# A change to a kernel

A Trainium2 kernel in Tile for eight cores. Each change is traced through the code before it is run; then its result is given, and at the end why.

## The inputs

From the reference program:

~~~python
D_MODEL = 1024
BATCH = 1
SEQ = 256
DEPTH = 2
CHUNK = 64
Q_BLOCK = 128
MEM_LEN = 256
GMLP_BLOCK = 128
A_GROUPS = 4
A_CH = 128
A_WIDTH = A_GROUPS * A_CH
B_HEADS = 4
B_HEAD_DIM = 128
B_WIDTH = B_HEADS * B_HEAD_DIM
C_HEADS = 4
C_QK_DIM = 64
C_V_DIM = 2 * C_QK_DIM
C_WIDTH = C_HEADS * C_V_DIM
D_GROUPS = 8
D_WIDTH = 512
CONV_W = 3
EVEN_IN = 2 * A_WIDTH + 3 * B_WIDTH + B_HEADS
ODD_IN = 2 * (2 * C_HEADS * C_QK_DIM) + C_WIDTH + 3 * D_WIDTH
EVEN_MIX = A_WIDTH + B_WIDTH
ODD_MIX = C_WIDTH + D_WIDTH
M_HEADS = 4
M_HEAD_DIM = D_MODEL // M_HEADS
D_FF = 2816
N_EXPERTS = 8
TOP_K = 2
D_FF_EXPERT = 3584
REL_BUCKETS = 32
REL_MAX_DIST = 128
EPS = 1e-6
N_EVEN = (DEPTH + 1) // 2
N_ODD = DEPTH // 2
kernel_name = 'hybrid_streaming_encoder_gmlp_fox_diffattn_shortconv_moe'
~~~

The reference program's inputs, by name, type and shape, before any split over the cores:

~~~text
x: bfloat16 [1, 256, 1024]
mem: bfloat16 [1, 256, 1024]
norm_mix: bfloat16 [2, 1024]
norm_mem_q: bfloat16 [2, 1024]
norm_mem_kv: bfloat16 [2, 1024]
norm_ffn: bfloat16 [2, 1024]
norm_final: bfloat16 [1024]
even_w_in: bfloat16 [1, 1024, 2564]
fox_b_f: bfloat16 [1, 4]
gmlp_v_gain: bfloat16 [1, 512]
gmlp_w_s: bfloat16 [1, 4, 128, 128]
gmlp_b_s: bfloat16 [1, 4, 128]
even_w_out: bfloat16 [1, 1024, 1024]
odd_w_in: bfloat16 [1, 1024, 3072]
diff_lambda_q1: bfloat16 [1, 64]
diff_lambda_k1: bfloat16 [1, 64]
diff_lambda_q2: bfloat16 [1, 64]
diff_lambda_k2: bfloat16 [1, 64]
diff_subln_gain: bfloat16 [1, 512]
conv_w: bfloat16 [1, 3, 512]
odd_w_out: bfloat16 [1, 1024, 1024]
rel_bias: bfloat16 [32, 4]
mem_w_q: bfloat16 [2, 1024, 1024]
mem_w_kv: bfloat16 [2, 1024, 2048]
mem_w_o: bfloat16 [2, 1024, 1024]
ffn_w_gate: bfloat16 [1, 1024, 2816]
ffn_w_up: bfloat16 [1, 1024, 2816]
ffn_w_down: bfloat16 [1, 2816, 1024]
router_w: bfloat16 [1, 1024, 8]
moe_w_gate: bfloat16 [1, 8, 1024, 3584]
moe_w_up: bfloat16 [1, 8, 1024, 3584]
moe_w_down: bfloat16 [1, 8, 3584, 1024]
~~~

## The kernel

This version passes the check below.

~~~python
import math
import ml_dtypes
import numpy as np
import concourse.bass as bass
from concourse import mybir
F32 = mybir.dt.float32
BF = mybir.dt.bfloat16
ACT = mybir.ActivationFunctionType
ALU = mybir.AluOpType
AX = mybir.AxisListType
EPS = 1e-6
NEG = -1.0e30
NWARM = 14
WINDOW = 4
LAM_INIT = 0.8 - 0.6 * math.exp(-0.3)
LNEXP = "natural_log_exp_and_others"
GELU = "gelu_apprx_tanh_and_others"
SILU = "silu_and_others"
GROUPS = [list(range(8))]
ALL8 = ("core_a", "core_b", "hbm")
QUAD = ("core_b", "hbm")
def input_shard_spec():
    return {
        "fox_b_f": (None, QUAD),
        "gmlp_v_gain": (None, QUAD),
        "gmlp_w_s": (None, QUAD, None, None),
        "gmlp_b_s": (None, QUAD, None),
        "diff_subln_gain": (None, QUAD),
        "conv_w": (None, None, QUAD),
        "rel_bias": (None, QUAD),
        "mem_w_q": (None, None, QUAD),
        "mem_w_o": (None, QUAD, None),
        "ffn_w_gate": (None, None, ALL8),
        "ffn_w_up": (None, None, ALL8),
        "ffn_w_down": (None, ALL8, None),
        "moe_w_gate": (None, ALL8, None, None),
        "moe_w_up": (None, ALL8, None, None),
        "moe_w_down": (None, ALL8, None, None),
    }
def rel_bucket_np(rel):
    n_half, max_exact = 16, 8
    ret = np.where(rel > 0, n_half, 0)
    n = np.abs(rel)
    nf = np.maximum(n, 1).astype(np.float32)
    large = max_exact + (
        np.log(nf / np.float32(max_exact)) / np.float32(math.log(128 / max_exact)) * np.float32(n_half - max_exact)
    ).astype(np.int32)
    large = np.minimum(large, n_half - 1)
    return ret + np.where(n < max_exact, n, large)
def const_tables():
    bf = ml_dtypes.bfloat16
    i = np.arange(128)
    k = np.arange(256)
    ident = np.eye(128)
    u0 = (i[:, None] <= k[None, :]).astype(np.float32)
    u1 = (128 + i[:, None] <= k[None, :]).astype(np.float32)
    iota = np.broadcast_to(1.0 + k[None, :], (128, 256))
    shared = np.concatenate([ident, u0, u1, iota], axis=1).astype(bf)
    masks = []
    for s in range(2):
        q = s * 128 + i
        causal = np.where(k[None, :] <= q[:, None], 0.0, NEG)
        chunk = np.where(k[None, :] // 64 <= q[:, None] // 64, 0.0, NEG)
        masks.append(np.concatenate([causal, chunk], axis=1))
    masks = np.concatenate(masks, axis=0).astype(bf)
    rel = np.minimum(np.arange(512) - 255, 255)
    onehot = (rel_bucket_np(rel)[None, :] == np.arange(32)[:, None]).astype(bf)
    return shared, masks, onehot
def kernel(tc, ins, outs):
    nc = tc.nc
    V, A, PE, GP, SP = nc.vector, nc.scalar, nc.tensor, nc.gpsimd, nc.sync
    pid = nc.partition_id()
    half = pid // 4
    g = pid % 4
    shared_np, masks_np, onehot_np = const_tables()
    shared_d = nc.inline_tensor(shared_np, name="c_shared")
    masks_d = nc.inline_tensor(masks_np, name="c_masks")
    onehot_d = nc.inline_tensor(onehot_np, name="c_onehot")
    scratch = nc.dram_tensor("skew", [128, 512], BF)
    pools = []
    def pool(**kw):
        p = tc.tile_pool(**kw)
        pools.append(p)
        return p.__enter__()
    cp = pool(name="const", bufs=1)
    wp = pool(name="w", bufs=19)
    fp = pool(name="fold", bufs=10)
    ap = pool(name="act", bufs=1)
    tp = pool(name="tmp", bufs=2)
    t1 = pool(name="tmp1", bufs=1)
    pa = pool(name="psa", bufs=4, space=bass.MemoryType.PSUM)
    pb = pool(name="psb", bufs=2, space=bass.MemoryType.PSUM)
    last_act = [None]
    def table(name):
        if last_act[0] is None:
            last_act[0] = A.preload_act_table_set(name)
            return
        with tc.issue_after(last_act[0].ins):
            last_act[0] = A.preload_act_table_set(name)
    def act(*args, **kw):
        if last_act[0] is None:
            last_act[0] = A.activation(*args, **kw)
        else:
            with tc.issue_after(last_act[0].ins):
                last_act[0] = A.activation(*args, **kw)
    def disjoint(*insts):
        for i, b in enumerate(insts):
            for a in insts[:i]:
                tc.declare_no_dep(b.ins, a.ins, reason="disjoint columns")
    def wslot(shape):
        return wp.tile(shape, BF, name="w", tag="w")
    def fslot(shape):
        return fp.tile(shape, BF, name="fw", tag="fw")
    def bank(shape, dt=F32):
        return pa.tile(shape, dt, name="pa", tag="pa")
    def wide(shape, dt=F32):
        return pb.tile(shape, dt, name="pb", tag="pb")
    rs_in = [cp.tile([128, 8, 256], BF, name=f"rs_in{i}")[:] for i in range(2)]
    for t in rs_in:
        V.memset(t, 0.0)
    issued = []
    behind = mybir.DependencyInfo(mybir.DependencyClass.Sync, mybir.DependencyReason.DATA)
    def load(out, in_):
        d = SP.dma_start(out, in_)
        if windowed[0] and len(issued) >= WINDOW:
            tc.add_manual_dep(d.ins, issued[-WINDOW].ins.name, behind, reason="loads in flight")
        if gate[0] is not None:
            tc.add_manual_dep(d.ins, gate[0].ins.name, behind, reason="loads behind an exchange")
            gate[0] = None
        issued.append(d)
    gate = [None]
    windowed = [True]
    x_sb = wslot([128, 2, 1024])
    for b in range(2):
        load(x_sb[:, b, :], ins["x"][0, b * 128 : (b + 1) * 128, :])
    cst = cp.tile([128, 896], BF, name="cst")
    A.dma_start(cst[:], shared_d[:])
    ident, u0, u1, iota = cst[:, 0:128], cst[:, 128:384], cst[:, 384:640], cst[:, 640:896]
    x_own = ap.tile([32, 1024], BF, name="x_own")
    load(x_own[:], ins["x"][0, bass.ds(pid * 32, 32), :])
    stack = ap.tile([32, 128], BF, name="stack")
    A.dma_start(stack[0:16, :], ins["norm_mix"][:, :].rearrange("l (k p) -> (l k) p", p=128))
    A.dma_start(stack[16:32, :], ins["norm_mem_kv"][:, :].rearrange("l (k p) -> (l k) p", p=128))
    stack2 = ap.tile([45, 128], BF, name="stack2")
    GP.dma_start(stack2[0:16, :], ins["norm_mem_q"][:, :].rearrange("l (k p) -> (l k) p", p=128))
    GP.dma_start(stack2[40:41, :], ins["gmlp_v_gain"][:, :])
    GP.dma_start(stack2[16:32, :], ins["norm_ffn"][:, :].rearrange("l (k p) -> (l k) p", p=128))
    GP.dma_start(stack2[32:40, :], ins["norm_final"][:].rearrange("(k p) -> k p", p=128))
    GP.dma_start(stack2[41:42, :], ins["diff_subln_gain"][:, :])
    GP.dma_start(stack2[42:45, :], ins["conv_w"][0])
    msk = cp.tile([128, 512], BF, name="msk")
    load(msk[:], masks_d[bass.ds(half * 128, 128), :])
    def col_slice(w, off):
        return w.rearrange("(k p) n -> p k n", p=128)[:, :, bass.ds(off, 128)]
    ew = ins["even_w_in"][0]
    w0a, w0b, w0c = wslot([128, 8, 2, 128]), wslot([128, 8, 2, 128]), wslot([128, 8, 128])
    load(w0b[:, :, 0, :], col_slice(ew, 512 + g * 128))
    load(w0a[:, :, 0, :], col_slice(ew, g * 128))
    load(w0c[:], col_slice(ew, 1536 + g * 128))
    load(w0a[:, :, 1, :], col_slice(ew, 1024 + g * 128))
    load(w0b[:, :, 1, :], col_slice(ew, 2048 + g * 128))
    wf = cp.tile([128, 8, 4], BF, name="wf")
    A.dma_start(wf[:], ew.rearrange("(k p) n -> p k n", p=128)[:, :, 2560:2564])
    bf_b = cp.tile([128, 1], BF, name="bf_b")
    A.dma_start(bf_b[:], ins["fox_b_f"][:, :].to_broadcast([128, 1]))
    ws_sb = ap.tile([128, 128], BF, name="ws_sb")
    A.dma_start(ws_sb[:], ins["gmlp_w_s"][0, 0])
    bs_b = cp.tile([128, 128], BF, name="bs_b")
    GP.dma_start(bs_b[:], ins["gmlp_b_s"][0].to_broadcast([128, 128]))
    mem_sb = wslot([128, 2, 1024])
    load(mem_sb[:], ins["mem"][0].rearrange("(b p) d -> p b d", p=128))
    def load_rows(src_of):
        t = wslot([128, 2, 1024])
        for j in range(2):
            load(t[:, j, :], src_of(j))
        return t
    def load_out_w(w):
        return load_rows(lambda j: w[bass.ds(j * 512 + g * 128, 128), :])
    def load_xattn(l):
        wq, wk, wv = wslot([128, 8, 256]), wslot([128, 8, 256]), wslot([128, 8, 256])
        kv = ins["mem_w_kv"][l].rearrange("(k p) n -> p k n", p=128)
        for h in range(2):
            load(wk[:, 4 * h : 4 * h + 4, :], kv[:, 4 * h : 4 * h + 4, bass.ds(g * 256, 256)])
        for h in range(2):
            load(wv[:, 4 * h : 4 * h + 4, :], kv[:, 4 * h : 4 * h + 4, bass.ds(1024 + g * 256, 256)])
        q = ins["mem_w_q"][l].rearrange("(k p) n -> p k n", p=128)
        for h in range(2):
            load(wq[:, 4 * h : 4 * h + 4, :], q[:, 4 * h : 4 * h + 4, :])
        wo = load_rows(lambda j: ins["mem_w_o"][l, j * 128 : (j + 1) * 128, :])
        return wq, wk, wv, wo
    wout0 = load_out_w(ins["even_w_out"][0])
    wq0, wk0, wv0, wo0 = load_xattn(0)
    fg = ins["ffn_w_gate"][0].rearrange("(k p) n -> p k n", p=128)
    fu = ins["ffn_w_up"][0].rearrange("(k p) n -> p k n", p=128)
    fm = [(0, 128), (128, 128), (256, 96)]
    wgu = []
    for off, m in fm:
        t = wslot([128, 2, 8, m])
        load(t[:, 0], fg[:, :, off : off + m])
        load(t[:, 1], fu[:, :, off : off + m])
        wgu.append(t)
    fd = ins["ffn_w_down"][0]
    wd_a = load_rows(lambda j: fd[j * 128 : (j + 1) * 128, :])
    wd_b = wslot([96, 1024])
    load(wd_b[:], fd[256:352, :])
    lamt = cp.tile([128, 4, 64], BF, name="lamt")
    for n, nm in enumerate(["diff_lambda_q1", "diff_lambda_k1", "diff_lambda_q2", "diff_lambda_k2"]):
        GP.dma_start(lamt[:, n, :], ins[nm][:, :].to_broadcast([128, 64]))
    oh_sb = ap.tile([32, 512], BF, name="oh_sb")
    GP.dma_start(oh_sb[:], onehot_d[:])
    rel_sb = cp.tile([32, 1], BF, name="rel_sb")
    GP.dma_start(rel_sb[:], ins["rel_bias"][:, :])
    wr = cp.tile([128, 8, 8], BF, name="wr")
    GP.dma_start(wr[:], ins["router_w"][0].rearrange("(k p) n -> p k n", p=128))
    mg = ins["moe_w_gate"][0, 0].rearrange("(k p) n -> p k n", p=128)
    mu = ins["moe_w_up"][0, 0].rearrange("(k p) n -> p k n", p=128)
    md = ins["moe_w_down"][0, 0]
    moe_tiles = {}
    def load_moe(i):
        j, w = i // 3, i % 3
        alloc = fslot if 18 <= i < 26 else wslot
        if w < 2:
            src = (mg, mu)[w]
            t = alloc([128, 8, 256])
            for h in range(2):
                load(t[:, 4 * h : 4 * h + 4, :], src[:, 4 * h : 4 * h + 4, j * 256 : (j + 1) * 256])
        else:
            t = alloc([128, 2, 1024])
            for r in range(2):
                load(t[:, r, :], md[(2 * j + r) * 128 : (2 * j + r + 1) * 128, :])
        moe_tiles[i] = t
    next_moe = [0]
    def load_moe_upto(n):
        while next_moe[0] < n:
            load_moe(next_moe[0])
            next_moe[0] += 1
    eps_t = cp.tile([128, 1], F32, name="eps_t")
    V.memset(eps_t[:], EPS)
    last_act[0] = A.preload_act_table_set(LNEXP)
    ones = cp.tile([128, 128], BF, name="ones")
    V.memset(ones[:], 1.0)
    gT = cp.tile([128, 77], F32, name="gT")
    def load_gains(src, off):
        n = src.shape[0]
        st_ps = bank([128, n], BF)
        PE.transpose(st_ps[:], src[:], ident[0:n, 0:n])
        V.tensor_copy(gT[:, off : off + n], st_ps[:])
    order = tc.manual_schedule(engines={mybir.EngineType.PE})
    order.__enter__()
    load_gains(stack, 0)
    rs_rv = [cp.tile([128, 8, 256], BF, name=f"rs_rv{i}")[:] for i in range(2)]
    ag = [cp.tile([128, 8, 8, 32], BF, name=f"ag_rv{i}")[:] for i in range(2)]
    ag_rv = ag[0]
    xn_lo = cp.tile([128, 8, 32], BF, name="xn_lo")
    ident32 = cp.tile([128, 128], F32, name="ident32")
    V.tensor_copy(ident32[:], ident)
    xT = cp.tile([128, 8, 32], F32, name="xT")
    xn = cp.tile([128, 8, 32], BF, name="xn")
    def gain(i, ntok):
        return gT[:, i * 8 : i * 8 + 8].unsqueeze(2).to_broadcast([128, 8, ntok])
    def rstd_from(ssq, n, name):
        r = tp.tile(list(ssq.shape), F32, name=name + "_r")
        act(r[:], ssq, ACT.Ln, bias=eps_t[0 : ssq.shape[0]], scale=1.0 / n)
        act(r[:], r[:], ACT.Exp, scale=-0.5)
        return r
    def rows_rstd(src, name):
        ssq = tp.tile([128, 2], F32, name=name + "_ssq")
        for b in range(2):
            junk = t1.tile([128, 1024], BF, name="junk", tag="junk")
            A.activation(junk[:], src[:, b, :], ACT.Square, accum_out=ssq[:, b : b + 1])
        return rstd_from(ssq[:], 1024, name)
    def rows_to_free(r, name):
        rb = t1.tile([128, 2, 128], F32, name="rb", tag="rb")
        ps = bank([128, 256])
        for b in range(2):
            V.tensor_scalar(rb[:, b, :], ones[:], r[:, b : b + 1], None, ALU.mult)
            PE.matmul(ps[:, b * 128 : (b + 1) * 128], rb[:, b, :], ident32[:], start=True, stop=True)
        t = ap.tile([128, 256], F32, name=name)
        V.tensor_copy(t[:], ps[:])
        return t
    def transpose_gain(src, dsts, first):
        for b in range(2):
            lo_eng = V if first else GP
            ps = wide([128, 8, 128], BF)
            for k in range(8):
                PE.transpose(ps[:, k, :], src[:, b, k * 128 : (k + 1) * 128], ident)
            bs = slice(b * 128, (b + 1) * 128)
            for hi, lo, gi in dsts:
                for ks in (slice(0, 4), slice(4, 8)):
                    x32 = tp.tile([128, 4, 128], F32, name="x32", tag="x32")
                    V.tensor_tensor(x32[:], ps[:, ks, :], gain(gi, 128)[:, ks, :], ALU.mult)
                    A.copy(hi[:, ks, bs], x32[:])
                    lo_eng.tensor_tensor(lo[:, ks, bs], x32[:], hi[:, ks, bs], ALU.subtract)
    xhl = [fslot([128, 8, 256]), fslot([128, 8, 256])]
    transpose_gain(x_sb, [(xhl[0], xhl[1], 0)], True)
    warm = bank([128, 512])
    for i in range(NWARM):
        PE.matmul(warm[:], ident, cst[:, 128:640], start=True, stop=True)
    xr = rows_rstd(x_sb, "x")
    xrB = rows_to_free(xr, "xrB")
    xo_ps = bank([128, 8, 32], BF)
    for k in range(8):
        PE.transpose(xo_ps[:, k, :], x_own[:, k * 128 : (k + 1) * 128], ident[0:32, 0:32])
    V.tensor_copy(xT[:], xo_ps[:])
    def own_tokens(src, name):
        t = tp.tile([128, 8, 128], BF, name="own", tag="own")
        V.tensor_copy(t[:], src[:, :, bass.ds(half * 128, 128)])
        return t
    def own_from_ag():
        t = tp.tile([128, 8, 128], BF, name="own", tag="own")
        V.tensor_copy(
            t[:].rearrange("p k (r t) -> p r k t", r=4), ag_rv[:, bass.ds(half * 4, 4), :, :]
        )
        return t
    def softmax_rows(lg, scale=None):
        nmx = tp.tile([128, 1], F32, name="nmx")
        V.tensor_reduce(nmx[:], lg, AX.X, ALU.max, negate=True)
        e = tp.tile([128, 256], F32, name="e", tag="e")
        ssum = tp.tile([128, 1], F32, name="ssum")
        if scale is None:
            act(e[:], lg, ACT.Exp, bias=nmx[:], accum_out=ssum[:])
        else:
            V.tensor_tensor(nmx[:], nmx[:], scale[:], ALU.mult)
            act(e[:], lg, ACT.Exp, scale=scale[:], bias=nmx[:], accum_out=ssum[:])
        r = tp.tile([128, 1], F32, name="rsm")
        V.reciprocal(r[:], ssum[:])
        return e, r
    def transpose_p(p):
        ps = bank([128, 2, 128], BF)
        for b in range(2):
            PE.transpose(ps[:, b, :], p[:, b * 128 : (b + 1) * 128], ident)
        pT = tp.tile([128, 2, 128], BF, name="pT", tag="pT")
        V.tensor_copy(pT[:], ps[:])
        return pT
    def emit_partial(pairs, hl=False):
        ps = wide([128, 8, 128])
        for n in range(8):
            for j, (w, y) in enumerate(pairs):
                PE.matmul(ps[:, n, :], w[:, n * 128 : (n + 1) * 128], y, start=(j == 0), stop=(j == len(pairs) - 1))
        own = bass.ds(half * 4, 4)
        da, db = [t[:, own, :].rearrange("p s (n t) -> p n s t", n=8) for t in rs_in]
        src = ps[:].rearrange("p n (s t) -> p n s t", s=4)
        lo, hi = slice(0, 4), slice(4, 8)
        if hl:
            A.copy(da[:, lo], src[:, lo])
            A.copy(da[:, hi], src[:, hi])
            V.tensor_tensor(db[:, lo], src[:, lo], da[:, lo], ALU.subtract)
            V.tensor_tensor(db[:, hi], src[:, hi], da[:, hi], ALU.subtract)
        else:
            a = V.tensor_copy(da[:, lo], src[:, lo])
            b = A.copy(da[:, hi], src[:, hi])
            disjoint(a, b)
    ccm = tc.collective(
        replica_groups=GROUPS, sems=15, shared_outs=[t.rearrange("p r f -> p (r f)") for t in rs_rv] + [t.rearrange("p r k t -> p (r k t)") for t in ag]
    )
    cc = ccm.__enter__()
    sem_i = [0]
    def next_sem():
        s = cc.sems[sem_i[0]]
        sem_i[0] += 1
        return s
    def busy(n):
        ps = bank([128, 512])
        for i in range(n):
            PE.matmul(ps[:], ident, cst[:, 128:640], start=True, stop=True)
    def reduce_scatter(src, quad, hl=False, pieces=0, raw=None, keep_busy=True):
        parts = rs_in if hl else [src]
        waits = []
        for t, rv in zip(parts, rs_rv):
            s = next_sem()
            waits.append((s, cc.remote_dma_broadcast_einops(rv, t, remote_sem=s, rearrange="R p S f -> S p R f"), rv))
        for s, inc, rv in waits:
            cc.wait_inc(s, inc, acquire=[rv])
        fill(pieces)
        if pieces == 0 and keep_busy:
            busy(7)
        ps = bank([128, 256])
        if quad:
            todo = [rv[:, bass.ds(half * 4 + i, 1), :] for rv in rs_rv[: len(parts)] for i in range(4)]
        else:
            todo = [rs_rv[0][:, i, :] for i in range(8)]
        for i, t in enumerate(todo):
            PE.matmul(ps[:], ident, t, start=(i == 0), stop=(i == len(todo) - 1))
        xflat = xT[:].rearrange("p k t -> p (k t)")
        if raw is not None:
            V.tensor_tensor(raw, ps[:], xflat, ALU.add)
        V.tensor_tensor(xflat, ps[:], xflat, ALU.add)
        if hl:
            V.tensor_tensor(xn_lo[:].rearrange("p k t -> p (k t)"), xflat, raw, ALU.subtract)
    def norm_own(gi, out, lo=None):
        sq = t1.tile([128, 8, 32], BF, name="sq", tag="sq")
        A.activation(sq[:], xT[:], ACT.Square)
        ps = bank([128, 32])
        for k in range(8):
            PE.matmul(ps[:], ones[:], sq[:, k, :], start=(k == 0), stop=(k == 7))
        xg = t1.tile([128, 8, 32], F32, name="xg", tag="xg")
        V.tensor_tensor(xg[:], xT[:], gain(gi, 32), ALU.mult)
        r = rstd_from(ps[:], 1024, "n")
        rb = r[:].unsqueeze(1).to_broadcast([128, 8, 32])
        if len(out.shape) == 4:
            V.tensor_tensor(
                out,
                xg[:].rearrange("p (i k) t -> p i k t", i=4),
                r[:].unsqueeze(1).unsqueeze(1).to_broadcast([128, 4, 2, 32]),
                ALU.mult,
            )
        elif lo is None:
            V.tensor_tensor(out, xg[:], rb, ALU.mult)
        else:
            V.tensor_tensor(xg[:], xg[:], rb, ALU.mult)
            V.tensor_copy(out, xg[:])
            V.tensor_tensor(lo, xg[:], out, ALU.subtract)
    def all_gather(dst=None, src=None, pieces=0, keep_busy=True, hl=False):
        jobs = [(dst, src)]
        if src is None:
            jobs = list(zip([t.rearrange("p r k t -> p r (k t)") for t in ag], [t[:].rearrange("p k t -> p (k t)") for t in (xn, xn_lo)]))
            jobs = jobs[: 2 if hl else 1]
        waits = []
        for d, t in jobs:
            s = next_sem()
            waits.append((s, cc.remote_dma_broadcast_einops(d, t, remote_sem=s, repeat="R p f -> S p R f"), d))
        for s, inc, d in waits:
            gate[0] = cc.wait_inc(s, inc, acquire=[d])
        fill(pieces)
        if pieces == 0 and keep_busy:
            busy(8)
    def boundary(src, quad, gi, in_rs=0, in_ag=0):
        reduce_scatter(src, quad, pieces=in_rs)
        norm_own(gi, xn[:])
        all_gather(pieces=in_ag)
    def tok_all(k):
        return ag_rv[:, :, k, :]
    def full_from_ag():
        t = fslot([128, 8, 256])
        for b in range(2):
            (V.tensor_copy, A.copy)[b](
                t[:, :, b * 128 : (b + 1) * 128].rearrange("p k (r t) -> p r k t", r=4),
                ag_rv[:, 4 * b : 4 * b + 4, :, :],
            )
        return t
    def acc_hl(out, pairs):
        n = len(pairs)
        for i, (a, b) in enumerate(pairs):
            PE.matmul(out, a, b, start=(i == 0), stop=(i == n - 1))
    folded = []
    work = [None]
    def fill(n=99):
        for _ in range(n):
            if next(work[0], 0) == 0:
                return
    mrB = []
    late = []
    partial1 = []
    def mem_fold(l):
        if l == 1:
            mT.append([fslot([128, 8, 256]) for i in range(2)])
            transpose_gain(mem_sb, [(mT[1][0], mT[1][1], 3)], False)
        kf = tp.tile([128, 2, 256], F32, name="kf", tag="kf")
        kT = ap.tile([128, 2, 2, 256], BF, name="kT")
        vT = ap.tile([128, 2, 256], BF, name="vT")
        mrB2 = mrB[0][:].unsqueeze(1).to_broadcast([128, 2, 256])
        yield
        wq, wk, wv, wo = late if l else (wq0, wk0, wv0, wo0)
        ps = bank([128, 2, 256])
        for h in range(2):
            if h:
                yield
            acc_hl(ps[:, h, :], [(wk[:, k, h * 128 : (h + 1) * 128], t[:, k, :]) for t in mT[l] for k in range(8)])
        V.tensor_tensor(kf[:], ps[:], mrB2, ALU.mult)
        A.copy(kT[:, 0], kf[:])
        V.tensor_tensor(kT[:, 1], kf[:], kT[:, 0], ALU.subtract)
        ps = bank([128, 2, 256])
        yield
        for h in range(2):
            if h:
                yield
            acc_hl(ps[:, h, :], [(wv[:, k, h * 128 : (h + 1) * 128], mT[l][0][:, k, :]) for k in range(8)])
        V.tensor_tensor(vT[:], ps[:], mrB2, ALU.mult)
        wqT = fslot([128, 2, 8, 128])
        for h in range(2):
            yield
            tps = wide([128, 8, 128], BF)
            for k in range(8):
                PE.transpose(tps[:, k, :], wq[:, k, h * 128 : (h + 1) * 128], ident)
            A.copy(wqT[:, h], tps[:])
        fa = [fslot([128, 8, 256]) for i in range(2)]
        for k2 in range(4):
            yield
            ps = bank([128, 2, 256])
            for k in range(2):
                acc_hl(ps[:, k, :], [(wqT[:, h, 2 * k2 + k, :], kT[:, i, h, :]) for h in range(2) for i in range(2)])
            for k in range(2):
                kk = 2 * k2 + k
                gk = gq[:, l * 8 + kk : l * 8 + kk + 1]
                A.mul(fa[0][:, kk, :], ps[:, k, :], gk)
                V.scalar_tensor_tensor(fa[1][:, kk, :], ps[:, k, :], gk, fa[0][:, kk, :], ALU.mult, ALU.subtract)
        partial1[:] = [fa, None]
        fb = fslot([128, 2, 1024])
        for b in range(2):
            yield
            ps = wide([128, 2, 512])
            for n in range(2):
                acc_hl(
                    ps[:, n, :],
                    [(vT[:, h, b * 128 : (b + 1) * 128], wo[:, h, n * 512 : (n + 1) * 512]) for h in range(2)],
                )
            A.copy(fb[:, b, :].rearrange("p (n f) -> p n f", n=2), ps[:])
        folded.append((fa, fb))
    def cross_attention(fold, xs):
        fa, fb = fold
        terms = [(x[:, k, :], f[:, k, :]) for x, f in zip((xs[0], xs[0], xs[-1]), (fa[0], fa[1], fa[0])) for k in range(8)]
        if len(xs) == 1:
            terms = terms[:16]
        sq = t1.tile([128, 8, 128], BF, name="junk", tag="junk")
        A.activation(sq[:], xs[0][:], ACT.Square)
        lg = bank([128, 256])
        acc_hl(lg[:], terms)
        ss = bank([128, 1])
        acc_hl(ss[:], [(sq[:, k, :], ones[:, 0:1]) for k in range(8)])
        e, r = softmax_rows(lg[:], rstd_from(ss[:], 1024, "q"))
        p = tp.tile([128, 256], BF, name="p", tag="p")
        V.tensor_scalar_mul(p[:], e[:], r[:])
        fill(1 if len(xs) > 1 else 99)
        pT = transpose_p(p)
        if len(xs) == 1:
            fa, fb = folded[1]
        emit_partial([(fb[:, b, :], pT[:, b, :]) for b in range(2)])
    xo0 = [t[:, :, bass.ds(half * 128, 128)] for t in xhl]
    ro = ap.tile([128, 1], F32, name="ro")
    V.tensor_copy(ro[:], xr[:, bass.ds(half, 1)])
    table(GELU)
    uv_ps = bank([128, 2, 128])
    acc_hl(uv_ps[:, 1, :], [(t[:, k, :], w0b[:, k, 0, :]) for t in xo0 for k in range(8)])
    acc_hl(uv_ps[:, 0, :], [(w0a[:, k, 0, :], t[:, k, :]) for t in xo0 for k in range(8)])
    ug = ap.tile([128, 2, 128], F32, name="ug")
    uz = t1.tile([128, 128], F32, name="uz")
    V.tensor_tensor(uz[:], uv_ps[:, 0, :], xrB[:, bass.ds(half * 128, 128)], ALU.mult)
    act(ug[:, 1, :], uv_ps[:, 1, :], ACT.Gelu_apprx_tanh, scale=ro[:])
    act(ug[:, 0, :], uz[:], ACT.Gelu_apprx_tanh)
    table(LNEXP)
    vv_ps = bank([128, 2, 136])
    for b in range(2):
        bs = slice(b * 128, (b + 1) * 128)
        acc_hl(vv_ps[:, b, 0:128], [(t[:, k, bs], w0b[:, k, 1, :]) for t in xhl[:1] for k in range(8)])
        acc_hl(vv_ps[:, b, 128:132], [(t[:, k, bs], wf[:, k, :]) for t in xhl for k in range(8)])
    kq_ps = bank([128, 2, 256])
    acc_hl(kq_ps[:, 0, :], [(w0c[:, k, :], t[:, k, :]) for t in xhl[:1] for k in range(8)])
    acc_hl(kq_ps[:, 1, 0:128], [(w0a[:, k, 1, :], t[:, k, :]) for t in xo0[:1] for k in range(8)])
    z = tp.tile([128, 2, 1], F32, name="z")
    V.tensor_tensor(z[:], vv_ps[:, :, 128:132][:, :, bass.ds(g, 1)], xr[:].unsqueeze(2), ALU.mult)
    V.tensor_scalar(z[:], z[:], bf_b[:], None, ALU.add)
    zn = tp.tile([128, 2, 1], F32, name="zn")
    V.tensor_scalar(zn[:], z[:], -1.0, None, ALU.mult)
    za = tp.tile([128, 2, 1], F32, name="za")
    V.tensor_tensor(za[:], z[:], zn[:], ALU.max)
    ez = tp.tile([128, 2, 1], F32, name="ez")
    act(ez[:], za[:], ACT.Exp, scale=-1.0)
    lz = tp.tile([128, 2, 1], F32, name="lz")
    act(lz[:], ez[:], ACT.Ln, bias=1.0)
    nls = tp.tile([128, 2, 1], F32, name="nls")
    V.tensor_scalar(zn[:], zn[:], 0.0, None, ALU.max)
    V.tensor_tensor(nls[:], zn[:], lz[:], ALU.add)
    nhi = tp.tile([128, 2, 1], BF, name="nhi")
    V.tensor_copy(nhi[:], nls[:])
    nlo = tp.tile([128, 2, 1], F32, name="nlo")
    V.tensor_tensor(nlo[:], nls[:], nhi[:], ALU.subtract)
    lsb = ap.tile([128, 4, 128], BF, name="lsb")
    for b in range(2):
        V.tensor_scalar(lsb[:, 2 * b, :], ones[:], nhi[:, b, :], None, ALU.mult)
        V.tensor_scalar(lsb[:, 2 * b + 1, :], ones[:], nlo[:, b, :], None, ALU.mult)
    vsq = t1.tile([128, 128], F32, name="vsq")
    vss = tp.tile([128, 1], F32, name="vss")
    A.activation(vsq[:], ug[:, 1, :], ACT.Square, accum_out=vss[:])
    vr = rstd_from(vss[:], 128, "v")
    vn = t1.tile([128, 128], BF, name="vn")
    vn_op = V.tensor_scalar_mul(vn[:], ug[:, 1, :], vr[:])
    mT = [[fslot([128, 8, 256]) for i in range(2)]]
    mr = rows_rstd(mem_sb, "m")
    transpose_gain(mem_sb, [(mT[0][0], mT[0][1], 2)], False)
    load_gains(stack2, 32)
    gq = cp.tile([128, 16], F32, name="gq")
    V.tensor_scalar(gq[:], gT[:, 32:48], 1.0 / 16.0, None, ALU.mult)
    wT_ps = bank([128, 128], BF)
    PE.transpose(wT_ps[:], ws_sb[:], ident)
    wT = ap.tile([128, 128], BF, name="wT")
    V.tensor_copy(wT[:], wT_ps[:])
    V.memset(wT[64:128, 0:64], 0.0)
    kT0 = ap.tile([128, 256], BF, name="kT0")
    V.tensor_tensor(kT0[:], kq_ps[:, 0, :], xrB[:], ALU.mult)
    vv0 = ap.tile([128, 2, 128], BF, name="vv0")
    for b in range(2):
        V.tensor_scalar(vv0[:, b, :], vv_ps[:, b, 0:128], xr[:, b : b + 1], None, ALU.mult)
    qT0 = ap.tile([128, 128], BF, name="qT0")
    V.scalar_tensor_tensor(
        qT0[:], kq_ps[:, 1, 0:128], 128.0 ** -0.5, xrB[:, bass.ds(half * 128, 128)], ALU.mult, ALU.mult
    )
    mx_ps = bank([128, 128])
    PE.matmul(mx_ps[:], vn[:], wT[:], start=True, stop=True)
    mixed = t1.tile([128, 128], F32, name="mixed")
    V.scalar_tensor_tensor(mixed[:], mx_ps[:], gT[:, 72:73], bs_b[:], ALU.mult, ALU.add)
    V.tensor_tensor(mixed[:], mixed[:], ug[:, 0, :], ALU.mult)
    yaT = ap.tile([128, 2, 128], BF, name="yaT")
    V.tensor_copy(yaT[:, 0, :], mixed[:])
    V.tensor_tensor(yaT[:, 1, :], mixed[:], yaT[:, 0, :], ALU.subtract)
    lg0 = bank([128, 256])
    PE.matmul(lg0[:], ident, msk[:, 0:256], start=True, stop=False)
    PE.matmul(lg0[:], qT0[:], kT0[:], start=False, stop=False)
    for b, u in ((0, u0), (1, u1)):
        PE.matmul(lg0[:], lsb[:, 2 * b, :], u, start=False, stop=False)
        PE.matmul(lg0[:], lsb[:, 2 * b + 1, :], u, start=False, stop=(b == 1))
    mrB.append(rows_to_free(mr, "mrB"))
    work[0] = mem_fold(0)
    e0, r0 = softmax_rows(lg0[:])
    p0 = tp.tile([128, 256], BF, name="p", tag="p")
    V.tensor_scalar_mul(p0[:], e0[:], r0[:])
    fill(2)
    pT0 = transpose_p(p0)
    yb_ps = bank([128, 128])
    for b in range(2):
        PE.matmul(yb_ps[:], vv0[:, b, :], pT0[:, b, :], start=(b == 0), stop=(b == 1))
    ybT = ap.tile([128, 128], BF, name="ybT")
    A.copy(ybT[:], yb_ps[:])
    fill(1)
    emit_partial(
        [(wout0[:, 0, :], yaT[:, 0, :]), (wout0[:, 0, :], yaT[:, 1, :]), (wout0[:, 1, :], ybT[:])], hl=True
    )
    with tc.issue_after(vn_op.ins):
        relb = cp.tile([32, 128], BF, name="relb")
        V.tensor_scalar(relb[:], ones[0:32, :], rel_sb[:], None, ALU.mult)
        tb_ps = bank([128, 512])
        PE.matmul(tb_ps[:], relb[:], oh_sb[:], start=True, stop=True)
        tb = ap.tile([128, 512], BF, name="tb")
        A.copy(tb[:], tb_ps[:])
        SP.dma_start(scratch[:], tb[:])
        bias = ap.tile([128, 256], BF, name="bias")
        flat = scratch[:].rearrange("p f -> (p f)")[0 : 128 * 511].rearrange("(p f) -> p f", f=511)
        SP.dma_start(bias[:], flat[:, bass.ds(255 - half * 128, 256)])
        lprod = t1.tile([128, 2, 64], F32, name="lprod")
        V.tensor_tensor(lprod[:], lamt[:, 0:4:2, :], lamt[:, 1:4:2, :], ALU.mult)
        lsum = tp.tile([128, 2], F32, name="lsum")
        V.tensor_reduce(lsum[:], lprod[:], AX.X, ALU.add)
        lexp = tp.tile([128, 2], F32, name="lexp")
        act(lexp[:], lsum[:], ACT.Exp)
        lam = cp.tile([128, 1], F32, name="lam")
        V.tensor_tensor(lam[:], lexp[:, 0:1], lexp[:, 1:2], ALU.subtract)
        V.tensor_scalar(lam[:], lam[:], LAM_INIT, None, ALU.add)
        gsub = cp.tile([128, 1], F32, name="gsub")
        V.tensor_scalar(gsub[:], gT[:, 73:74], 1.0 - LAM_INIT, None, ALU.mult)
    reduce_scatter(None, True, hl=True, pieces=6, raw=xn[:].rearrange("p k t -> p (k t)"))
    all_gather(hl=True, pieces=99)
    late.extend(load_xattn(1))
    work[0] = mem_fold(1)
    xs0 = []
    for i in range(2):
        t = tp.tile([128, 8, 128], BF, name="own", tag="own")
        V.tensor_copy(
            t[:].rearrange("p k (r t) -> p r k t", r=4), ag[i][:, bass.ds(half * 4, 4), :, :]
        )
        xs0.append(t)
    cross_attention(folded[0], xs0)
    boundary(rs_in[0], True, 6, 1, 1)
    ow = ins["odd_w_in"][0]
    w1a, w1b, w1c = wslot([128, 8, 4, 64]), wslot([128, 8, 2, 128]), wslot([128, 8, 2, 128])
    owr = ow.rearrange("(k p) n -> p k n", p=128)
    for j in range(4):
        load(w1a[:, :, j, :], owr[:, :, bass.ds(j * 256 + g * 64, 64)])
    load(w1b[:, :, 0, :], col_slice(ow, 1024 + g * 128))
    load(w1b[:, :, 1, :], col_slice(ow, 1536 + g * 128))
    load(w1c[:, :, 0, :], col_slice(ow, 2048 + g * 128))
    load(w1c[:, :, 1, :], col_slice(ow, 2560 + g * 128))
    wout1 = load_out_w(ins["odd_w_out"][0])
    load_moe_upto(2)
    marks = []
    def gated(ps, m, dst):
        sil = tp.tile([128, 256], F32, name="sil", tag="sil")
        act(sil[0:m], ps[0:m, 0, :], ACT.Silu)
        marks.append(V.tensor_tensor(dst, sil[0:m], ps[0:m, 1, :], ALU.mult))
    hT = ap.tile([128, 3, 256], BF, name="hT")
    table(SILU)
    for j, (off, m) in enumerate(fm):
        ps = bank([128, 2, 256])
        for i in range(2):
            for k in range(8):
                PE.matmul(ps[0:m, i, :], wgu[j][:, i, k, :], tok_all(k), start=(k == 0), stop=(k == 7))
        gated(ps, m, hT[0:m, j, :])
    table(LNEXP)
    evacs = []
    rsv = rs_in[1].rearrange("p s (n t) -> p n s t", n=8)
    for q in range(2):
        ps = wide([128, 4, 256])
        for n in range(4):
            ns = slice((4 * q + n) * 128, (4 * q + n + 1) * 128)
            PE.matmul(ps[:, n, :], wd_a[:, 0, ns], hT[:, 0, :], start=True, stop=False)
            PE.matmul(ps[:, n, :], wd_a[:, 1, ns], hT[:, 1, :], start=False, stop=False)
            PE.matmul(ps[:, n, :], wd_b[:, ns], hT[0:96, 2, :], start=False, stop=True)
        for h in range(2):
            evacs.append(
                (V.tensor_copy, A.copy)[h](
                    rsv[:, 4 * q + 2 * h : 4 * q + 2 * h + 2],
                    ps[:, 2 * h : 2 * h + 2, :].rearrange("p n (s t) -> p n s t", s=8),
                )
            )
    disjoint(*evacs)
    boundary(rs_in[1], False, 1, 2, 2)
    load_moe_upto(13)
    k1_ps = bank([128, 256])
    for k in range(8):
        PE.matmul(k1_ps[:], w1a[:, k, 2:4, :], tok_all(k), start=(k == 0), stop=(k == 7))
    kT1 = ap.tile([128, 256], BF, name="kT1")
    A.copy(kT1[:], k1_ps[:])
    xo1 = own_from_ag()
    q1_ps = bank([128, 128])
    for k in range(8):
        PE.matmul(q1_ps[:], w1a[:, k, 0:2, :], xo1[:, k, :], start=(k == 0), stop=(k == 7))
    qT1 = ap.tile([128, 128], BF, name="qT1")
    A.mul(qT1[:], q1_ps[:], 0.125)
    lgs = []
    for i in range(2):
        lg = bank([128, 256])
        PE.matmul(lg[:], ident, msk[:, 256:512], start=True, stop=False)
        PE.matmul(lg[:], ident, bias[:], start=False, stop=False)
        PE.matmul(lg[:], qT1[64 * i : 64 * i + 64, :], kT1[64 * i : 64 * i + 64, :], start=False, stop=True)
        lgs.append(lg)
    v1_ps = bank([128, 2, 128])
    xa1 = full_from_ag()
    for b in range(2):
        for k in range(8):
            PE.matmul(v1_ps[:, b, :], xa1[:, k, b * 128 : (b + 1) * 128], w1b[:, k, 0, :], start=(k == 0), stop=(k == 7))
    v1 = ap.tile([128, 2, 128], BF, name="v1")
    V.tensor_copy(v1[:], v1_ps[:])
    hg_ps = bank([128, 2, 256])
    for i, w in enumerate((w1b[:, :, 1, :], w1c[:, :, 1, :])):
        for k in range(8):
            PE.matmul(hg_ps[:, i, :], w[:, k, :], tok_all(k), start=(k == 0), stop=(k == 7))
    gb_ps = bank([128, 128])
    for k in range(8):
        PE.matmul(gb_ps[:], w1c[:, k, 0, :], xo1[:, k, :], start=(k == 0), stop=(k == 7))
    hs = t1.tile([128, 256], F32, name="hs")
    A.copy(hs[:], hg_ps[:, 0, :])
    yc = ap.tile([128, 258], F32, name="ycv")
    V.memset(yc[:, 0:2], 0.0)
    V.tensor_tensor(yc[:, 2:258], hs[:], hg_ps[:, 1, :], ALU.mult)
    yo = t1.tile([128, 130], F32, name="yo")
    V.tensor_copy(yo[:], yc[:, bass.ds(half * 128, 130)])
    c0 = t1.tile([128, 128], F32, name="c0")
    V.tensor_scalar_mul(c0[:], yo[:, 0:128], gT[:, 74:75])
    V.scalar_tensor_tensor(c0[:], yo[:, 1:129], gT[:, 75:76], c0[:], ALU.mult, ALU.add)
    V.scalar_tensor_tensor(c0[:], yo[:, 2:130], gT[:, 76:77], c0[:], ALU.mult, ALU.add)
    ydT = ap.tile([128, 128], BF, name="ydT")
    V.tensor_tensor(ydT[:], c0[:], gb_ps[:], ALU.mult)
    (e1, r1), (e2, r2) = softmax_rows(lgs[0][:]), softmax_rows(lgs[1][:])
    V.tensor_tensor(r2[:], r2[:], lam[:], ALU.mult)
    t2 = t1.tile([128, 256], F32, name="t2")
    V.tensor_scalar_mul(t2[:], e2[:], r2[:])
    pd = tp.tile([128, 256], BF, name="p", tag="p")
    V.scalar_tensor_tensor(pd[:], e1[:], r1[:], t2[:], ALU.mult, ALU.subtract)
    pTd = transpose_p(pd)
    o_ps = bank([128, 128])
    for b in range(2):
        PE.matmul(o_ps[:], v1[:, b, :], pTd[:, b, :], start=(b == 0), stop=(b == 1))
    osq = t1.tile([128, 128], BF, name="osq")
    A.activation(osq[:], o_ps[:], ACT.Square)
    os_ps = bank([128, 128])
    PE.matmul(os_ps[:], ones[:], osq[:], start=True, stop=True)
    orr = rstd_from(os_ps[:], 128, "o")
    ycT = ap.tile([128, 128], BF, name="ycT")
    V.scalar_tensor_tensor(ycT[:], o_ps[:], gsub[:], orr[:], ALU.mult, ALU.mult)
    emit_partial([(wout1[:, 0, :], ycT[:]), (wout1[:, 1, :], ydT[:])])
    reduce_scatter(rs_in[0], True, pieces=2, raw=xn[:].rearrange("p k t -> p (k t)"))
    all_gather(pieces=2)
    load_moe_upto(18)
    cross_attention(partial1, [own_from_ag()])
    boundary(rs_in[0], True, 7)
    order.__exit__(None, None, None)
    rt_ps = bank([128, 2, 8])
    ha = full_from_ag()
    for b in range(2):
        for k in range(8):
            PE.matmul(rt_ps[:, b, :], ha[:, k, b * 128 : (b + 1) * 128], wr[:, k, :], start=(k == 0), stop=(k == 7))
    htok = fslot([128, 2, 1024])
    load_moe_upto(26)
    for b in range(2):
        tps = wide([128, 1024], BF)
        for k in range(8):
            PE.transpose(tps[:, k * 128 : (k + 1) * 128], ha[:, k, b * 128 : (b + 1) * 128], ident)
        tok_copy = A.copy(htok[:, b, :], tps[:])
    lgt = tp.tile([128, 2, 8], F32, name="lgt")
    V.tensor_copy(lgt[:], rt_ps[:])
    top = tp.tile([128, 2, 8], F32, name="top")
    for b in range(2):
        V.max(top[:, b, :], lgt[:, b, :])
    own = tp.tile([128, 2, 1], F32, name="ownl")
    V.tensor_copy(own[:], lgt[:, :, bass.ds(pid, 1)])
    sel = tp.tile([128, 2, 1], F32, name="sel")
    V.tensor_tensor(sel[:], own[:], top[:, :, 1:2], ALU.is_ge)
    selb = tp.tile([128, 2, 1], BF, name="selb")
    V.tensor_copy(selb[:], sel[:])
    pos_ps = bank([128, 4])
    PE.matmul(pos_ps[:, 0:1], u0[:, 0:128], selb[:, 0, :], start=True, stop=True)
    PE.matmul(pos_ps[:, 1:2], u0[:, 128:256], selb[:, 0, :], start=True, stop=False)
    PE.matmul(pos_ps[:, 1:2], u1[:, 128:256], selb[:, 1, :], start=False, stop=True)
    for b in range(2):
        PE.matmul(pos_ps[:, 2:3], ones[:], selb[:, b, :], start=(b == 0), stop=(b == 1))
    pos = tp.tile([128, 2], F32, name="pos")
    V.tensor_tensor(pos[:], pos_ps[:, 0:2], sel[:].rearrange("p b o -> p (b o)"), ALU.mult)
    cnt_i = cp.tile([128, 1], mybir.dt.int32, name="cnt_i")
    V.tensor_copy(cnt_i[:], pos_ps[:, 2:3])
    dd = tp.tile([128, 2, 2], F32, name="dd")
    V.tensor_tensor(dd[:, :, 0:1], top[:, :, 1:2], top[:, :, 0:1], ALU.subtract)
    V.tensor_tensor(dd[:, :, 1:2], own[:], top[:, :, 0:1], ALU.subtract)
    ex = tp.tile([128, 2, 2], F32, name="ex")
    act(ex[:], dd[:], ACT.Exp)
    with tc.issue_after(tok_copy.ins):
        table(SILU)
    den = tp.tile([128, 2, 1], F32, name="den")
    V.tensor_scalar(den[:], ex[:, :, 0:1], 1.0, None, ALU.add)
    V.reciprocal(den[:], den[:])
    gt = tp.tile([128, 2, 1], F32, name="gt")
    V.tensor_tensor(gt[:], ex[:, :, 1:2], den[:], ALU.mult)
    ghl = tp.tile([128, 2, 2], BF, name="ghl")
    V.tensor_copy(ghl[:, :, 0:1], gt[:])
    V.tensor_tensor(ghl[:, :, 1:2], gt[:], ghl[:, :, 0:1], ALU.subtract)
    def expert_pass(base, get, first):
        S = t1.tile([128, 2, 128], BF, name="S", tag="S")
        for b in range(2):
            V.tensor_scalar(S[:, b, :], iota[:, base : base + 128], pos[:, b : b + 1], None, ALU.is_equal)
        hg = t1.tile([128, 8, 128], BF, name="hg", tag="hg")
        hps = wide([128, 8, 128])
        for k in range(8):
            for b in range(2):
                PE.matmul(hps[:, k, :], htok[:, b, k * 128 : (k + 1) * 128], S[:, b, :], start=(b == 0), stop=(b == 1))
        disjoint(V.tensor_copy(hg[:, 0:4, :], hps[:, 0:4, :]), A.copy(hg[:, 4:8, :], hps[:, 4:8, :]))
        sps = bank([128, 2, 128], BF)
        gps = bank([128, 2])
        for b in range(2):
            PE.transpose(sps[:, b, :], S[:, b, :], ident)
            PE.matmul(gps[:], S[:, b, :], ghl[:, b, :], start=(b == 0), stop=(b == 1))
        ST = t1.tile([128, 2, 128], BF, name="ST", tag="ST")
        V.tensor_copy(ST[:], sps[:])
        gl = t1.tile([128, 1], F32, name="gl", tag="gl")
        V.tensor_copy(gl[:], gps[:, 0:1])
        gc = t1.tile([128, 1], F32, name="gc", tag="gc")
        V.tensor_tensor(gc[:], gps[:, 1:2], gl[:], ALU.add)
        yps = wide([128, 2, 512])
        pend = []
        def down(hm, wd, j):
            for i in range(2):
                for n in range(2):
                    PE.matmul(
                        yps[:, n, :], hm[:, i, :], wd[:, i, n * 512 : (n + 1) * 512], start=(j == 0 and i == 0), stop=(j == 13 and i == 1)
                    )
        for j in range(14):
            ps = bank([128, 2, 2, 128])
            tg, tu, td = get(3 * j), get(3 * j + 1), get(3 * j + 2)
            for i in range(2):
                for w, t in enumerate((tg, tu)):
                    acc_hl(ps[:, w, i, :], [(t[:, k, i * 128 : (i + 1) * 128], hg[:, k, :]) for k in range(8)])
            if pend:
                down(*pend.pop())
            sil = tp.tile([128, 2, 128], F32, name="sil", tag="sil")
            act(sil[:], ps[:, 0], ACT.Silu)
            hm = tp.tile([128, 2, 128], BF, name="hm", tag="hm", bufs=3)
            V.tensor_tensor(hm[:], sil[:], ps[:, 1], ALU.mult)
            pend.append((hm, td, j))
        down(*pend.pop())
        table(LNEXP)
        y = [t1.tile([128, 512], BF, name=f"y{i}", tag=f"y{i}") for i in range(2)]
        V.tensor_scalar(y[0][:], yps[:, 0, :], gc[:], None, ALU.mult)
        A.mul(y[1][:], yps[:, 1, :], gc[:])
        evacs = []
        for q in range(2):
            ops = wide([128, 4, 256])
            for n in range(4):
                PE.matmul(ops[:, n, :], y[q][:, n * 128 : (n + 1) * 128], ST[:], start=True, stop=True)
            for h in range(2):
                src = ops[:, 2 * h : 2 * h + 2, :].rearrange("p n (s t) -> p n s t", s=8)
                dst = rsv[:, 4 * q + 2 * h : 4 * q + 2 * h + 2]
                if not first:
                    V.tensor_tensor(dst, src, dst, ALU.add)
                else:
                    evacs.append((V.tensor_copy, A.copy)[h](dst, src))
        disjoint(*evacs)
    def prefetched(i):
        load_moe_upto(min(42, i + 26))
        return moe_tiles[i]
    expert_pass(0, prefetched, True)
    count = nc.values_load(
        cnt_i[0:1, 0:1], min_val=0, max_val=256, skip_runtime_bounds_check_because="a count of at most 256 tokens"
    )
    with tc.If(count > 128):
        def again(i):
            if i not in redo:
                load_moe(i)
                redo.add(i)
            return moe_tiles[i]
        redo = set()
        last_act[0] = None
        windowed[0] = False
        table(SILU)
        expert_pass(128, again, False)
    last_act[0] = None
    reduce_scatter(rs_in[1], False, keep_busy=False)
    xf = cp.tile([128, 2, 4, 32], BF, name="xf")
    norm_own(8, xf[:].rearrange("p k i t -> p i k t"))
    ft_ps = bank([128, 2, 128], BF)
    for k in range(2):
        PE.transpose(ft_ps[:, k, :], xf[:, k, :, :], ident)
    ft = cp.tile([128, 256], BF, name="ft")
    V.tensor_copy(ft[:].rearrange("p (k d) -> p k d", k=2), ft_ps[:])
    og = ag[1].rearrange("p r k t -> p r (k t)")
    all_gather(og, ft[:], keep_busy=False)
    ccm.__exit__(None, None, None)
    od = outs[0][0].rearrange("(r t) (i f) -> i t r f", t=32, i=4)
    for i in range(4):
        (SP, A)[i % 2].dma_start(od[i], og[32 * i : 32 * i + 32, :, :])
    for p in reversed(pools):
        p.__exit__(None, None, None)
~~~

## The check

Each version is built for the chip and then run in the instruction-level simulator with its race detector on. The run must end, and the outputs must be finite and agree with the reference within bounds. A version can fail by a data race, a semaphore race, a deadlock, NaN or inf, wrong values, a read of memory that it has not written, or a refusal by the build. The simulator fills memory that was never written with NaN and refuses most reads of bytes that still belong to an earlier tile. Tile gives a tile its slot at its first write; tiles of one tag take their slots in the order in which the code first writes them, while other ready work may be reordered; a deadlock over slots is found when the kernel is built.

## Change 1, to the kernel above

~~~diff
--- before.py
+++ after.py
@@ -10,6 +10,7 @@
 AX = mybir.AxisListType
 EPS = 1e-6
 NEG = -1.0e30
+TIERS = (96, 112, 128)
 NWARM = 14
 WINDOW = 4
 LAM_INIT = 0.8 - 0.6 * math.exp(-0.3)
@@ -820,7 +821,7 @@
     ghl = tp.tile([128, 2, 2], BF, name="ghl")
     V.tensor_copy(ghl[:, :, 0:1], gt[:])
     V.tensor_tensor(ghl[:, :, 1:2], gt[:], ghl[:, :, 0:1], ALU.subtract)
-    def expert_pass(base, get, first):
+    def gather(base):
         S = t1.tile([128, 2, 128], BF, name="S", tag="S")
         for b in range(2):
             V.tensor_scalar(S[:, b, :], iota[:, base : base + 128], pos[:, b : b + 1], None, ALU.is_equal)
@@ -841,37 +842,59 @@
         V.tensor_copy(gl[:], gps[:, 0:1])
         gc = t1.tile([128, 1], F32, name="gc", tag="gc")
         V.tensor_tensor(gc[:], gps[:, 1:2], gl[:], ALU.add)
+        return hg, ST, gc
+    NSLOT = 26
+    slots = [moe_tiles[i][:].rearrange("p a b -> p (a b)") for i in range(NSLOT)]
+    def expert_tile(i):
+        return slots[i % NSLOT].rearrange("p (a b) -> p a b", a=2 if i % 3 == 2 else 8)
+    def load_slot(i):
+        j, t = i // 3, expert_tile(i)
+        for h in range(2):
+            if i % 3 < 2:
+                src = (mg, mu)[i % 3]
+                load(t[:, 4 * h : 4 * h + 4, :], src[:, 4 * h : 4 * h + 4, j * 256 : (j + 1) * 256])
+            else:
+                load(t[:, h, :], md[(2 * j + h) * 128 : (2 * j + h + 1) * 128, :])
+    def used(i):
+        if i + NSLOT < 42:
+            load_slot(i + NSLOT)
+    def expert_pass(gathered, first, C):
+        hg, ST, gc = gathered
         yps = wide([128, 2, 512])
         pend = []
-        def down(hm, wd, j):
+        def down(hm, j):
+            wd = expert_tile(3 * j + 2)
             for i in range(2):
                 for n in range(2):
                     PE.matmul(
-                        yps[:, n, :], hm[:, i, :], wd[:, i, n * 512 : (n + 1) * 512], start=(j == 0 and i == 0), stop=(j == 13 and i == 1)
+                        yps[0:C, n, :], hm[:, i, :], wd[:, i, n * 512 : (n + 1) * 512], start=(j == 0 and i == 0), stop=(j == 13 and i == 1)
                     )
+            used(3 * j + 2)
         for j in range(14):
             ps = bank([128, 2, 2, 128])
-            tg, tu, td = get(3 * j), get(3 * j + 1), get(3 * j + 2)
+            tg, tu = expert_tile(3 * j), expert_tile(3 * j + 1)
             for i in range(2):
                 for w, t in enumerate((tg, tu)):
-                    acc_hl(ps[:, w, i, :], [(t[:, k, i * 128 : (i + 1) * 128], hg[:, k, :]) for k in range(8)])
+                    acc_hl(ps[:, w, i, 0:C], [(t[:, k, i * 128 : (i + 1) * 128], hg[:, k, 0:C]) for k in range(8)])
             if pend:
                 down(*pend.pop())
+            used(3 * j)
+            used(3 * j + 1)
             sil = tp.tile([128, 2, 128], F32, name="sil", tag="sil")
-            act(sil[:], ps[:, 0], ACT.Silu)
+            act(sil[:, :, 0:C], ps[:, 0, :, 0:C], ACT.Silu)
             hm = tp.tile([128, 2, 128], BF, name="hm", tag="hm", bufs=3)
-            V.tensor_tensor(hm[:], sil[:], ps[:, 1], ALU.mult)
-            pend.append((hm, td, j))
+            V.tensor_tensor(hm[:, :, 0:C], sil[:, :, 0:C], ps[:, 1, :, 0:C], ALU.mult)
+            pend.append((hm[:, :, 0:C], j))
         down(*pend.pop())
         table(LNEXP)
         y = [t1.tile([128, 512], BF, name=f"y{i}", tag=f"y{i}") for i in range(2)]
-        V.tensor_scalar(y[0][:], yps[:, 0, :], gc[:], None, ALU.mult)
-        A.mul(y[1][:], yps[:, 1, :], gc[:])
+        V.tensor_scalar(y[0][0:C], yps[0:C, 0, :], gc[0:C], None, ALU.mult)
+        A.mul(y[1][0:C], yps[0:C, 1, :], gc[0:C])
         evacs = []
         for q in range(2):
             ops = wide([128, 4, 256])
             for n in range(4):
-                PE.matmul(ops[:, n, :], y[q][:, n * 128 : (n + 1) * 128], ST[:], start=True, stop=True)
+                PE.matmul(ops[:, n, :], y[q][0:C, n * 128 : (n + 1) * 128], ST[0:C], start=True, stop=True)
             for h in range(2):
                 src = ops[:, 2 * h : 2 * h + 2, :].rearrange("p n (s t) -> p n s t", s=8)
                 dst = rsv[:, 4 * q + 2 * h : 4 * q + 2 * h + 2]
@@ -880,24 +903,33 @@
                 else:
                     evacs.append((V.tensor_copy, A.copy)[h](dst, src))
         disjoint(*evacs)
-    def prefetched(i):
-        load_moe_upto(min(42, i + 26))
-        return moe_tiles[i]
-    expert_pass(0, prefetched, True)
+    gathered = gather(0)
     count = nc.values_load(
         cnt_i[0:1, 0:1], min_val=0, max_val=256, skip_runtime_bounds_check_because="a count of at most 256 tokens"
     )
-    with tc.If(count > 128):
-        def again(i):
-            if i not in redo:
-                load_moe(i)
-                redo.add(i)
-            return moe_tiles[i]
-        redo = set()
+    def first_pass(C):
+        issued.clear()
         last_act[0] = None
-        windowed[0] = False
-        table(SILU)
-        expert_pass(128, again, False)
+        expert_pass(gathered, True, C)
+    def by_count(sizes):
+        if len(sizes) > 1:
+            with tc.If(count <= sizes[0]) as c:
+                first_pass(sizes[0])
+            with c.Else():
+                by_count(sizes[1:])
+            return
+        first_pass(128)
+        with tc.If(count > 128):
+            issued.clear()
+            windowed[0] = False
+            last_act[0] = None
+            table(SILU)
+            for i in range(42 - NSLOT):
+                load_slot(i)
+            expert_pass(gather(128), False, 128)
+            windowed[0] = True
+    by_count(TIERS)
+    issued.clear()
     last_act[0] = None
     reduce_scatter(rs_in[1], False, keep_busy=False)
     xf = cp.tile([128, 2, 4, 32], BF, name="xf")
~~~

### Trace

1. The hunks in order.
 - `TIERS = (96, 112, 128)` is a new constant.
 - `expert_pass` loses its head to `gather(base)`: tags `S`, `hg`, `ST`, `gl`, `gc` and PSUM tags `pb` (`hps`) and `pa` (`sps`, `gps`). It returns `hg, ST, gc`.
 - `slots`, `expert_tile`, `load_slot` and `used` address 26 existing weight tiles as a ring, in place of fresh tiles for weights 26 to 41.
 - `expert_pass(gathered, first, C)` narrows the columns of `hg`, `ps`, `sil` and `hm`, and the partitions of `yps`, `y`, `gc` and `ST`, to C.
 - `gather(0)` and `values_load` move ahead of the first pass.
 - `by_count` emits the pass three times in nested branches, with the overflow pass inside the last. `issued`, `windowed` and `last_act` are reset around it.

2. Ring shapes. Are all 26 tiles the same size? `load_moe` makes `[128, 8, 256]` or `[128, 2, 1024]`, each 2048 BF16 elements per partition. `"p a b -> p (a b)"` flattens either one. Weight 26 goes to slot 0, which held a gate tile; 26 % 3 = 2, so the view is `[128, 2, 1024]` and `load_slot` takes `md` rows from j = 8, namely 2048 to 2303. Weight 41 goes to slot 15, j = 13, `md` rows 3328 to 3583, the end of 3584. In bounds.

3. Are the 26 tiles written and still owned? `load_moe_upto(26)` runs before the top-2 code, so `moe_tiles` has keys 0 to 25. Tiles 0 to 17 take 18 of 19 `w` slots, and 18 to 25 take 8 of 10 `fw` slots, with `ha` and `htok` the other two. No later `wslot` or `fslot` call is printed, so nothing evicts them, and later accesses keep them alive. The bytes belong to the tile the view names.

4. Ring order, first pass.
 - j = 0: matmuls read slots 0 and 1, `pend` is empty, then `used(0)` and `used(1)` load 26 and 27 into them.
 - j = 1: reads 3 and 4, then `down(hm, 0)` reads slot 2, `used(2)` loads 28 into slot 2, then 29 and 30 go to slots 3 and 4.
 - j = 5: reads 15 and 16, then `down` for j = 4 reads 14 and loads 40; `used(15)` loads 41; `used(16)` does nothing, because 42 < 42 is false.
 - j = 8: reads 24 and 25, and its down weight 26 is read one trip later from slot 0.
 - j = 9: reads 27 and 28 from slots 1 and 2.
 - j = 13: reads 39 and 40 from slots 13 and 14; the final `down` reads 41 from slot 15.
 Each load is traced after the last read of its old contents and before the first read of its new ones. Tile therefore records the write-after-read and read-after-write edges and generates the semaphores.

5. Can SP stall in a cycle? The loads on SP wait for PE matmuls that come earlier in the trace. PE trips need weights 26 or later only from j = 9, while load 26 needs only j = 0. The window edge points four loads back, always to an earlier SP instruction. `gate[0]` was consumed by the first load of weight 18 after the last exchange, so no stale gate edge enters a branch. No cycle.

6. Manual edges across branches. Could `issued[-WINDOW]` name a load in a branch not taken? `first_pass` begins with `issued.clear()`, and the overflow block clears again and sets `windowed[0] = False`. After the whole tree `issued.clear()` runs once more. Every window edge stays inside its own pass.

7. The overflow pass. After pass one, slots 0 to 15 hold 26 to 41, and 16 to 25 are untouched. `for i in range(42 - NSLOT)` reloads 0 to 15. Then the second pass finds 0 to 25 in place and its `used` calls refill 26 to 41. Weights are right in both passes.

8. Numbers with C = 96 or 112. `iota` holds 1 + k, and `pos` runs from 1 to the count, so a count at most C fills columns 0 to count − 1 of `S`, all below C. Cut columns are zero selections. Contraction over `y[q][0:C]` with `ST[0:C]` drops only zero rows. With count 96 the 96 branch runs and with 97 the 112 branch. Above 112 the 128 branch runs, with the overflow pass above 128. No token is lost.

9. Unwritten bytes. `sil`, `hm`, `yps` and `y` are written for 0:C and read for 0:C; `pend` carries `hm[:, :, 0:C]`. `gc` and `ST` are written whole. No read exceeds its write.

10. PSUM. `ps` is 2 × 2 × 128 fp32 = 2048 bytes, one bank, with four groups finished one after another. The Trainium skill's PSUM page says `first_mm` clears bits, not data, so finished groups survive. `yps[0:112]` covers four quadrants; its two n groups lie in different banks, so starting one does not clear the other. Partitions 112 to 127 are not read. Output starts at partition 0 and a contraction of 112 rows starts there too; the passing code already uses partial counts 45 and 96. For `ops` in the first pass, V reads the first bank and A the second, so they do not collide.

11. `t1` slots, one buffer each. `gather(128)` rewrites tags `hg`, `ST` and `gc` inside the nested block, while the earlier tiles were last read in `first_pass`. Could the new first write wait on a release that never comes? The last reader in program order is `first_pass(128)`, directly before that nested `If`; readers in the other two branches are earlier in trace order. A release depending on all accessors can stand before the nested block. How the builder places releases over sibling branches is not printed, so some risk remains. `htok` and `pos` are read there and not replaced since.

12. PSUM tag `pb`, two buffers. `hps` is evacuated in `gather`, then `yps`, `ops` and `ops` rotate; the third needs `yps` read into `y`, which precedes the matmuls. No circular need.

13. Activation tables. `first_pass` sets `last_act[0] = None` and loads no table. SILU was preloaded after `ex` and after `tok_copy`, ahead of the `If`. Each pass ends with `table(LNEXP)`, and the overflow pass calls `table(SILU)` first. `A.copy` and `A.mul` are cheap filler functions, which the skill's ScalarE page places in every set. After the tree every path leaves LNEXP for `norm_own`.

14. Branch structure. `c.Else()` directly follows its `If` on every level. `count` is read from `cnt_i`, written before `gather(0)`. The exchange follows the tree, and its reads of `rs_in[1]` come after every branch's writes. `disjoint` only drops edges between evacuations of different columns within one pass, and the overflow adds get normal edges.

15. Forecast. No certain fault was found. The riskiest new access is the in-place reload of a ring slot, closed by `used(...)` being emitted after the matmuls that read the slot. The second risk is the release of `hg`, `ST` and `gc` across nested branches, where a slot deadlock would be the likeliest failure. A pass is expected.

Verdict before the run: it passes the check (chance of passing: 75 in 100).

### Result

The version deadlocked.

~~~text
concourse.bass_interp.DeadlockException: Deadlock detected!
Tile hg_3581 (needed by I-3544, BassTileConditionalBlock from kernel.py::922) is waiting for a slot of tag 'hg' (without tag= or offset=, a tile's tag is its name) of pool 'tmp1' (bufs=1); all of that tag's slots are held by hg_1625.
If the tiles on a line above must be live at the same time, raise bufs= for their tag or give some of them another tag.
Core 0 deadlocked waiting for tile slot hg_3581 (space=SB, bytes=262144, tag=Some("hg_tmp1_117")) in instruction I-3544
~~~

## Trying a fix

The message says that `hg_3581`, first written inside the conditional block from line 922, waits for the one `hg` buffer of `tmp1`, held by `hg_1625`. Counting from the last hunk, line 922 is `with tc.If(count > 128):`. `hg_1625` comes from `gathered = gather(0)`, outside the tree, and `first_pass` reads it in every arm. Its release therefore likely stands after the outermost conditional block, a single scheduling unit, while `expert_pass(gather(128), False, 128)` needs the slot inside it. That call sets the deadlock off; step 11 left this placement open. `ST` and `gc` have the same pattern; `S` and `gl` are read only within `gather`. The repair must let the overflow gather need no slot held outside. Refilling one hoisted set of the three tiles does so without the space that new tags would take.

~~~diff
--- before.py
+++ after.py
@@ -822,9 +822,11 @@
     V.tensor_copy(ghl[:, :, 0:1], gt[:])
     V.tensor_tensor(ghl[:, :, 1:2], gt[:], ghl[:, :, 0:1], ALU.subtract)
+    hg = t1.tile([128, 8, 128], BF, name="hg", tag="hg")
+    ST = t1.tile([128, 2, 128], BF, name="ST", tag="ST")
+    gc = t1.tile([128, 1], F32, name="gc", tag="gc")
     def gather(base):
         S = t1.tile([128, 2, 128], BF, name="S", tag="S")
         for b in range(2):
             V.tensor_scalar(S[:, b, :], iota[:, base : base + 128], pos[:, b : b + 1], None, ALU.is_equal)
-        hg = t1.tile([128, 8, 128], BF, name="hg", tag="hg")
         hps = wide([128, 8, 128])
         for k in range(8):
@@ -837,9 +839,7 @@
             PE.transpose(sps[:, b, :], S[:, b, :], ident)
             PE.matmul(gps[:], S[:, b, :], ghl[:, b, :], start=(b == 0), stop=(b == 1))
-        ST = t1.tile([128, 2, 128], BF, name="ST", tag="ST")
         V.tensor_copy(ST[:], sps[:])
         gl = t1.tile([128, 1], F32, name="gl", tag="gl")
         V.tensor_copy(gl[:], gps[:, 0:1])
-        gc = t1.tile([128, 1], F32, name="gc", tag="gc")
         V.tensor_tensor(gc[:], gps[:, 1:2], gl[:], ALU.add)
         return hg, ST, gc
~~~

Each of the three tags now has one tile, first written by `gather(0)`, so the nested block requests no second slot and the space total is unchanged. The overflow writes now depend on the last reads of `first_pass(128)`, which precede them in trace order. `disjoint` drops only the edge between the two `hg` copies, as `emit_partial` already does on reused buffers. What remains is a second fault that the build stopped before, in the nested arms or the ring reloads; a pass is more likely. Chance of passing: 77 in 100.

The patched version passed the check.

The run confirms that refilling one set of `hg`, `ST` and `gc` cures the deadlock for the check; no chip ran it. The forecast's "requests no second slot" holds for those three tags only: `gather(128)` still requests `S` and `gl`, and the pass shows that they need no mending. With one buffer per tag the refill had to follow the first pass's reads anyway, so neither overlap nor any part of the change is given up. The message names `hg` alone, and the run does not show whether `ST` and `gc` needed the hoist too.

## Why change 1 failed

The deciding rule comes from Tile's scheduling model: a conditional block is scheduled as one unit, and a tile's release depends on all its accessors. A tile allocated before the tree and read in its arms therefore holds its slot until the whole outer conditional is finished.

In the kernel before change 1, the first pass and its reads of `hg` stood ahead of the only `If`, so the slot was free by then.

On a chip. The build stops while the instructions are being ordered, so no program exists and nothing reaches a chip.

The trace in hindsight. Step 11 went wrong. It named the right tags and asked the right question, then answered it with "A release depending on all accessors can stand before the nested block", leaving only some risk. It took the last reader in program order, `first_pass(128)`, as the point of release.

Two printed facts contradicted that. `gathered = gather(0)` stands outside `by_count(TIERS)`, and `first_pass(sizes[0])` reads the same tiles in the sibling arms, so the accessors lie all through the outer conditional. A release belonging outside a unit cannot occur halfway through one of its arms. The closing step did name this slot deadlock as the likeliest failure, yet set the chance at 75.

Step 14 checked the placement of each `Else`, the source of `count`, the exchange after the tree and the `disjoint` edges, but not which tiles live across the tree. Steps 4, 8 and 10, on the ring slots, the count tiers and the PSUM banks, hold, and the patched version passes with those lines as they were.

To carry over. When a change first writes a tile before a conditional and still uses it in the arms or later, check whether anything inside that conditional, in an arm or in a nested block, requests a new tile of the same tag while no other buffer of the tag is free. The outer tile used in the arms keeps its slot until the whole conditional ends.
